# A change to a kernel

A Trainium2 kernel in raw Bass. Each change is traced through the code before it is run; then its result is given, and at the end why.

## The inputs

From the reference program:

~~~python
D_MODEL = 1024
BATCH = 1
SEQ = 256
DEPTH = 2
EPS = 1e-6
Q_BLOCK = 128
RET_HEADS = 4
RET_DK = 128
RET_DV = 256
RET_CHUNK = 128
DIFF_HEADS = 8
DIFF_DH = 64
MLA_HEADS = 16
MLA_Q_LORA = 256
MLA_KV_LORA = 128
MLA_NOPE = 64
MLA_ROPE = 32
MLA_V = 64
ROPE_THETA = 10000.0
REL_BUCKETS = 32
REL_MAX_DIST = 128
D_FF = 4 * D_MODEL
N_BRANCH = 3
RET_QK_W = RET_HEADS * RET_DK
RET_V_W = RET_HEADS * RET_DV
DIFF_QK_W = 2 * DIFF_HEADS * DIFF_DH
DIFF_V_W = DIFF_HEADS * 2 * DIFF_DH
MLA_QH = MLA_NOPE + MLA_ROPE
MLA_KVH = MLA_NOPE + MLA_V
MLA_V_W = MLA_HEADS * MLA_V
IN_SPLITS = (RET_QK_W, RET_QK_W, RET_V_W, RET_V_W,
             DIFF_QK_W, DIFF_QK_W, DIFF_V_W,
             MLA_Q_LORA, MLA_KV_LORA, MLA_ROPE,
             N_BRANCH * D_MODEL)
D_IN = sum(IN_SPLITS)
kernel_name = 'hybrid_gated_retention_diffattn_mla_block'
_drawn_inputs = setup_inputs
def setup_inputs(seed: int = 0) -> dict:
    key = jax.random.key(seed)
    ks = jax.random.split(key, 32)
    f32 = jnp.float32
    def w(k, shape, fan_in):
        return jax.random.normal(k, shape, f32) * fan_in ** -0.5
    def gain(k, shape):
        return 1.0 + 0.05 * jax.random.normal(k, shape, f32)
    L = DEPTH
    return {
        'x': jax.random.normal(ks[0], (BATCH, SEQ, D_MODEL), f32),
        'rel_bias': 0.5 * jax.random.normal(ks[1], (REL_BUCKETS, DIFF_HEADS), f32),
        'pre_mix_g': gain(ks[2], (L, D_MODEL)),
        'w_in': w(ks[3], (L, D_MODEL, D_IN), D_MODEL),
        'w_ret_o': w(ks[4], (L, RET_V_W, D_MODEL), RET_V_W),
        'lambda_q1': 0.1 * jax.random.normal(ks[5], (L, DIFF_DH), f32),
        'lambda_k1': 0.1 * jax.random.normal(ks[6], (L, DIFF_DH), f32),
        'lambda_q2': 0.1 * jax.random.normal(ks[7], (L, DIFF_DH), f32),
        'lambda_k2': 0.1 * jax.random.normal(ks[8], (L, DIFF_DH), f32),
        'diff_subln_g': gain(ks[9], (L, 2 * DIFF_DH)),
        'w_diff_o': w(ks[10], (L, DIFF_V_W, D_MODEL), DIFF_V_W),
        'mla_q_norm_g': gain(ks[11], (L, MLA_Q_LORA)),
        'w_mla_uq': w(ks[12], (L, MLA_Q_LORA, MLA_HEADS * MLA_QH), MLA_Q_LORA),
        'mla_kv_norm_g': gain(ks[13], (L, MLA_KV_LORA)),
        'w_mla_ukv': w(ks[14], (L, MLA_KV_LORA, MLA_HEADS * MLA_KVH), MLA_KV_LORA),
        'w_mla_o': w(ks[15], (L, MLA_V_W, D_MODEL), MLA_V_W),
        'w_out': w(ks[16], (L, D_MODEL, D_MODEL), D_MODEL),
        'post_mix_g': gain(ks[17], (L, D_MODEL)),
        'pre_mlp_g': gain(ks[18], (L, D_MODEL)),
        'w_up': w(ks[19], (L, D_MODEL, D_FF), D_MODEL),
        'w_down': w(ks[20], (L, D_FF, D_MODEL), D_FF),
        'post_mlp_g': gain(ks[21], (L, D_MODEL)),
    }
def setup_inputs(seed=0):
    import zlib
    import numpy as np
    out = dict(_drawn_inputs(seed))
    spreads = {}
    factors = {'mla_q_norm_g': 5.84, 'mla_kv_norm_g': 3.135}
    for name, (base, spread) in spreads.items():
        noise = np.random.default_rng([zlib.crc32(name.encode()), seed]).standard_normal(out[name].shape)
        drawn = base * np.exp(spread * noise) if base else spread * noise
        out[name] = __import__('jax').numpy.asarray(drawn.astype(out[name].dtype))
    for name, factor in factors.items():
        out[name] = (out[name] * factor).astype(out[name].dtype)
    return out
~~~

## The kernel

This version passes the check below. Parts that the changes do not touch are left out, as marked.

~~~python
import math
from contextlib import ExitStack
import numpy as np
import concourse.bass as bass
from concourse import mybir
F32 = mybir.dt.float32
F32R = mybir.dt.float32r
ALU = mybir.AluOpType
ACT = mybir.ActivationFunctionType
ENG = mybir.EngineType
P = 128
L, S, DM, FF = 2, 256, 1024, 4096
TT = S // P
KD = DM // P
EPS = 1e-6
RH, RDK, RDV = 4, 128, 256
DH, DD = 8, 64
MH, MN, MR, MV = 16, 64, 32, 64
MQ = MN + MR
QL, KVL = 256, 128
LAT = QL + KVL + MR
# ... lines 22 to 29 left out
K_ID = 0
# ... lines 31 to 33 left out
K_MC = K_RS + TT * RDK
K_MS = K_MC + TT * MR
# ... lines 36 to 40 left out
def weight_units():
    units = []
    def rows(name, col, n):
        units.extend((name, 2 * P * i, col, 2, n) for i in range(4))
    rows("w_in", C_LAT, LAT)
# ... lines 46 to 52 stand in the diff
        rows(name, col, 512)
        rows(name, col + 512, 512)
    for rows_half in range(2):
        for cols_half in range(2):
            units.extend(("w_out", 2 * P * (2 * rows_half + i), 512 * cols_half, 2, 512) for i in range(2))
# ... lines 58 to 65 left out
    down(7)
    return units
# ... lines 68 to 83 stand in the diff
    return n
N_GROUPS = _groups()
def group(first):
    return GROUPS[first][1]
# ... lines 88 to 117 left out
def build(nc, io):
    with ExitStack() as ctx:
        def sb(name, shape, dt=F32):
            return ctx.enter_context(nc.sbuf_tensor(name, shape, dt))
        def sem(name):
            return ctx.enter_context(nc.semaphore(name))
# ... lines 124 to 136 left out
        area_d = sb("area_d", [P, 8192])
        area_e = sb("area_e", [P, 6144])
        area_g = sb("area_g", [P, 2048])
        area_r = sb("area_r", [P, 2, 1024])
        qkT = sb("qkT", [MQ, 2 * S])
# ... lines 142 to 158 left out
        def view(area, first, shape):
            n = int(np.prod(shape))
# ... lines 161 to 168 stand in the diff
        merged = view(area_d, 4096, (TT, DM))
        tanh_g1 = view(area_d, 6144, (TT, DM))
        dqT = view(area_e, 0, (DH, S))
        dkT = view(area_e, 2048, (DH, S))
        dv_rows = view(area_e, 4096, (TT, DM))
        lat = view(area_e, 0, (TT, LAT))
        r_rows = view(area_e, 1024, (TT, RH, RDK))
# ... lines 176 to 181 stand in the diff
        rqT = area_r[:, 0, :].rearrange("p (h s) -> p h s", h=RH)
        rkT = area_r[:, 1, :].rearrange("p (h s) -> p h s", h=RH)
# ... lines 184 to 186 left out
        lat_junk = view(area_g, 0, (TT, QL + KVL))
        hid_hi = dT_hi[:, :, :].rearrange("p (b k) s -> p b k s", b=2)
        hid_lo = dT_lo[:, :, :].rearrange("p (b k) s -> p b k s", b=2)
        ident = const[:, K_ID:K_ID + P]
# ... lines 191 to 193 left out
        m_cos = const[:, K_MC:K_MC + TT * MR].rearrange("p (t n) -> p t n", t=TT)
        m_sin = const[:, K_MS:K_MS + TT * MR].rearrange("p (t n) -> p t n", t=TT)
        G = ctx.enter_context(nc.psum_tensor("G", [P, 2, TT, 512], F32))
        A = ctx.enter_context(nc.psum_tensor("A", [P, 4, 512], F32))
# ... lines 198 to 274 left out
        unit_used = sem("unit_used")
# ... lines 276 to 293 left out
        lat_rows_made = sem("lat_rows_made")
        lat_turned = sem("lat_turned")
# ... lines 296 to 310 stand in the diff
        exp_made = sem("exp_made")
        probs_made = sem("probs_made")
        probs_turned = sem("probs_turned")
        probsT_made = sem("probsT_made")
        mix_made = sem("mix_made")
# ... lines 316 to 337 left out
        def left_banks(n):
            first = next(f for f, (_, g) in GROUPS.items() if g == n)
            half = first % 8 // 4 ^ (U_DQ % 8 // 4)
            if first == U_LAT:
# ... lines 342 to 351 stand in the diff
            if U_RG <= first < U_RG + 8:
                return silu_made, half + 1
# ... lines 354 to 356 left out
            for i, base in enumerate((U_MLAO, U_DIFFO, U_RETO)):
# ... lines 358 to 365 left out
        def layer(l):
            with nc.Block() as block:
# ... lines 368 to 384 left out
                def _(pool):
                    steps = [0]
                    def settle(ins):
                        steps[0] += 1
                        ins.then_inc(pool_step, 1)
                        pool.wait_ge(pool_step, steps[0])
# ... lines 391 to 408 left out
                    def split(u):
                        _, _, _, kt, n = UNITS[u]
                        pool.wait_ge(hi_made, u + 1)
                        nc.gpsimd.tensor_tensor(w_lo[:, u % SLOTS, 0:kt * n], raw[:, u % SLOTS, 0:kt * n],
                                                f32(w_hi[:, u % SLOTS, 0:kt * n]), ALU.subtract).then_inc(pool_lo_made, 1)
                        pool.wait_ge(pool_lo_made, sum(p <= u for p in POOL_UNITS))
                    inverse_roots(SUMS[0:4])
# ... lines 416 to 425 stand in the diff
                        inverse_rms(J_HEAD + DH + k, 2, [(0, 2, RDV)])
                    inverse_roots(SUMS[4:8])
# ... lines 428 to 430 left out
                def _(act):
                    def split(u):
                        _, _, _, kt, n = UNITS[u]
                        act.wait_ge(raw_in[u % SLOTS], 16 * (u // SLOTS + 1))
                        if u >= SLOTS:
                            act.wait_ge(unit_used, u - SLOTS + 1)
                        nc.scalar.activation(w_hi[:, u % SLOTS, 0:kt * n], raw[:, u % SLOTS, 0:kt * n],
                                             ACT.Copy).then_inc(hi_made, 1)
                    def wait_group(first):
                        act.wait_ge(unit_used, first + GROUPS[first][0])
# ... lines 441 to 454 left out
                    def normed_hi(norm, t, b):
                        act.wait_ge(xn_turned, normed_by(norm, t, b))
                        nc.scalar.activation(hT_hi[:, 4 * b:4 * b + 4, t * P:(t + 1) * P],
                                             A[:, 2 * t + b, :].rearrange("p (k s) -> p k s", k=4),
                                             ACT.Copy).then_inc(h_hi_made, 1)
                    def before_mla(u):
                        if u == U_LAT + 4:
                            wait_group(U_LAT)
                            rows = G[:, group(U_LAT) % 2, :, 0:LAT]
                            for t in range(TT):
                                nc.scalar.activation(lat_junk[:, t, 0:QL], rows[:, t, 0:QL], ACT.Square,
                                                     accum_out=ss[:, J_LAT, t:t + 1])
                            for t in range(TT):
                                ins = nc.scalar.activation(lat_junk[:, t, QL:], rows[:, t, QL:QL + KVL], ACT.Square,
                                                           accum_out=ss[:, J_LAT, 2 + t:3 + t])
                            ins.then_inc(stats_made, 1)
# ... lines 471 to 476 stand in the diff
                                nc.scalar.activation(bT_hi[:, k, :], src, ACT.Copy,
                                                     scale=gl[:, g:g + 1]).then_inc(lat_hi_made, 1)
                        for i, first in enumerate((U_RQ, U_RK)):
                            if u == first + 4:
                                wait_group(first)
                                if i:
# ... lines 483 to 500 stand in the diff
                                nc.scalar.activation(area_r[:, i, :], A[:, 2:4, :].rearrange("p a b -> p (a b)"),
                                                     ACT.Copy).then_inc(r_cols_made, 1)
# ... lines 503 to 515 left out
                    def probs_cols(H):
                        J = mix_index(H)
# ... lines 518 to 523 left out
                    def mixed(H):
                        J, K = mix_index(H), head_index(H)
# ... lines 526 to 530 left out
                        if K is not None and K < DH:
# ... lines 532 to 542 left out
                            ins.then_inc(head_stats, 1)
                        if K is not None and K >= DH:
                            act.wait_ge(mix_made, J + 1)
                            for t in range(TT):
                                ins = nc.scalar.activation(junk[:, t * RDV:(t + 1) * RDV], A[:, 3, t * RDV:(t + 1) * RDV], ACT.Square,
                                                           accum_out=ss[:, J_HEAD + K, t:t + 1])
                            ins.then_inc(stats_made, 1)
                    def head_cols(H):
                        K = head_index(H)
                        if K is None:
                            return
                        act.wait_ge(head_turned, K + 1)
                        if K < DH:
                            nc.scalar.activation(dT_hi[:, K, :], A[:, 0, 0:S], ACT.Copy,
                                                 scale=gl[:, G_SUB:G_SUB + 1]).then_inc(head_hi, 1)
                        else:
                            r = K - DH
# ... lines 560 to 579 stand in the diff
                        for first, out in ((U_G2, tanh_g), (U_RG, rg_rows), (U_G1, tanh_g1), (U_G0, tanh_g)):
                            for half in range(2):
                                if u == first + 4 * half + 4:
# ... lines 583 to 585 left out
                                    if first == U_RG:
                                        act.wait_ge(mix_made, MH)
# ... lines 588 to 591 left out
                    def merged_cols(half):
                        act.wait_ge(merged_turned, half + 1)
                        nc.scalar.activation(hT_hi[:, 4 * half:4 * half + 4, :].rearrange("p k s -> p (k s)"),
                                             A[:, 2 * half:2 * half + 2, :].rearrange("p a b -> p (a b)"),
                                             ACT.Copy, scale=0.5).then_inc(merged_hi, 1)
                    def hidden(u):
                        for j in range(8):
# ... lines 599 to 604 left out
                            if j == 0 and u == U_UP[1] + 2:
                                act.wait_ge(hid_turned, 1)
                                nc.scalar.activation(hid_hi[:, 0, :, :].rearrange("p k s -> p (k s)"),
                                                     A[:, 0:2, :].rearrange("p a b -> p (a b)"),
                                                     ACT.Copy).then_inc(hid_hi_made, 1)
                            if j >= 1 and u == U_UP[j] + 5:
                                act.wait_ge(square_made, j + 1)
                                if j >= 2:
                                    act.wait_ge(unit_used, U_DN[j - 2] + 4)
                                nc.scalar.activation(hid_hi[:, j % 2, :, :].rearrange("p k s -> p (k s)"), square_h,
                                                     ACT.Copy).then_inc(hid_hi_made, 1)
# ... lines 616 to 623 left out
                    split(2)
                    normed_hi(PRE_MIX, 1, 0)
# ... lines 626 to 632 stand in the diff
                            split(u + 3)
                            before_mla(u)
                        attention(u)
                        gates(u)
                        if u == U_RETO:
                            act.dma_start(area_e[:, 2048:2048 + 4 * DM],
# ... lines 639 to 667 left out
                def _(dve):
                    steps, reads = [0], [0]
                    def settle(ins):
                        steps[0] += 1
                        ins.then_inc(dve_step, 1)
                        dve.wait_ge(dve_step, steps[0])
# ... lines 674 to 678 left out
                    def wait_group(first):
                        dve.wait_ge(unit_used, first + GROUPS[first][0])
# ... lines 681 to 709 left out
                    def rope(out, src, cos, sin, half, tmp):
                        nc.vector.tensor_tensor(out, src, cos, ALU.mult)
                        nc.vector.tensor_tensor(tmp[..., 0:half], src[..., half:], sin[..., 0:half], ALU.mult)
                        return nc.vector.tensor_tensor(tmp[..., half:], src[..., 0:half], sin[..., half:], ALU.mult)
                    def before_mla(u):
                        if u == U_LAT + 6:
# ... lines 716 to 719 left out
                            nc.vector.tensor_tensor(kpe_tmp[:, :, 0:MR], kpe_tmp[:, :, 0:MR], kpe_tmp[:, :, MR:2 * MR],
                                                    ALU.add).then_inc(kpe_made, 1)
                            for t in range(TT):
                                nc.vector.tensor_scalar(lat[:, t, 0:QL], lat[:, t, 0:QL], rstd[:, J_LAT, t:t + 1], None,
                                                        ALU.mult)
                                ins = nc.vector.tensor_scalar(lat[:, t, QL:QL + KVL], lat[:, t, QL:QL + KVL],
                                                              rstd[:, J_LAT, 2 + t:3 + t], None, ALU.mult)
                            ins.then_inc(lat_rows_made, 1)
# ... lines 728 to 734 left out
                        for i, first in enumerate((U_RQ, U_RK)):
                            if u == first + 4:
                                dve.wait_ge(r_copied, i + 1)
                                if i:
                                    dve.wait_ge(r_turned, 1)
                                cos = r_cos.rearrange("p t (h n) -> p t h n", h=1).broadcast_to([P, TT, RH, RDK])
# ... lines 741 to 759 stand in the diff
                        dve.wait_ge(scores_made, H + 1)
                        b = H % 2
                        if H >= MH + 2 * DH:
# ... lines 763 to 765 left out
                            if r >= 2:
                                dve.wait_ge(mix_made, MH + DH + r - 1)
# ... lines 768 to 782 left out
                    def probs_of(H):
                        J = mix_index(H)
# ... lines 785 to 806 left out
                    def pair_lo(H):
                        J = mix_index(H)
# ... lines 809 to 812 left out
                    def head_rows_of(H):
# ... lines 814 to 831 left out
                        ins.then_inc(head_rows, 1)
                    def head_cols(H):
                        K = head_index(H)
                        if K is None:
                            return
                        dve.wait_ge(head_hi, K + 1)
                        if K < DH:
                            nc.vector.scalar_tensor_tensor(dT_lo[:, K, :], A[:, 0, 0:S], gl[:, G_SUB:G_SUB + 1],
                                                           f32(dT_hi[:, K, :]), ALU.mult, ALU.subtract).then_inc(head_lo, 1)
                        else:
                            r = K - DH
                            nc.vector.scalar_tensor_tensor(
                                bT_lo[:, 2 * r:2 * r + 2, :].rearrange("p k s -> p (k s)"), A[:, 0, :], 0.5,
# ... lines 845 to 856 stand in the diff
                            pair_lo(s // 2 - 2)
                            head_cols(s // 2 - 3)
                    def evacuate(u):
                        for first, out in ((U_DQ, dqT), (U_DK, dkT)):
                            for half in range(2):
                                if u == first + 4 * half + 4:
                                    wait_group(first + 4 * half)
                                    nc.vector.tensor_copy(
                                        out[:, 4 * half:4 * half + 4, :].rearrange("p k s -> p (k s)"),
                                        G[:, group(first + 4 * half) % 2, :, :].rearrange("p a b -> p (a b)")
                                    ).then_inc(evacuated, 1)
                        for first, out in ((U_DV, dv_rows), (U_RV, rv_rows)):
                            for half in range(2):
# ... lines 870 to 876 stand in the diff
                            cols = slice(512 * half, 512 * half + 512)
                            if u == U_RG + 4 * half + 4:
                                first = U_RG + 4 * half
                                dve.wait_ge(tanh_made, tanh_index(first) + 1)
                                for t in range(TT):
                                    ins = nc.vector.scalar_tensor_tensor(rg_rows[:, t, cols], rg_rows[:, t, cols], 1.0,
                                                                         G[:, group(first) % 2, t, :], ALU.add, ALU.mult)
                                ins.then_inc(silu_made, 1)
                            for i, (first, gate, gate_first) in enumerate((
                                    (U_MLAO, tanh_g, U_G2), (U_DIFFO, tanh_g1, U_G1), (U_RETO, tanh_g, U_G0))):
                                if u == first + 4 * half + 4:
# ... lines 888 to 893 left out
                                    ins.then_inc(gated, 1)
# ... lines 895 to 975 left out
                def _(pe):
                    def three(out, stationary, moving, start, stop, check=False):
                        for i, (a, b) in enumerate(((0, 0), (0, 1), (1, 0))):
                            ins = nc.tensor.matmul(out, stationary[a], moving[b], start=start and i == 0,
                                                   stop=stop and i == 2, skip_group_check=check)
                        return ins
                    def tokens_stationary(u, first_tile, acts, outs, start, stop, tiles=range(TT)):
                        _, _, _, kt, n = UNITS[u]
                        pe.wait_ge(*lo_ready(u))
                        for kk in range(kt):
                            k = first_tile + kk
                            for t in tiles:
                                last = three(outs[t],
                                             (acts[0][:, k, t * P:(t + 1) * P], acts[1][:, k, t * P:(t + 1) * P]),
                                             (w_hi[:, u % SLOTS, kk * n:(kk + 1) * n],
                                              w_lo[:, u % SLOTS, kk * n:(kk + 1) * n]),
# ... lines 992 to 1006 stand in the diff
                        if n >= 2:
                            pe.wait_ge(*left_banks(n - 2))
# ... lines 1009 to 1031 stand in the diff
                                acts = acts_b
                            if U_DIFFO <= u < U_RETO:
                                acts = acts_d
                            tokens_stationary(u, 2 * i, acts, [pair[:, t, 0:n] for t in range(TT)], start, stop
                                              ).then_inc(unit_used, 1)
                    def latents():
                        for t in range(TT):
                            for i in range(4):
                                u = U_LAT + i
                                pe.wait_ge(h_lo_made, normed_by(PRE_MIX, t, i // 2))
                                last = tokens_stationary(u, 2 * i, acts_h, [G[:, 0, tt, 0:LAT] for tt in range(TT)],
                                                         i == 0, i == 3, [t])
                                if t == 1:
                                    last.then_inc(unit_used, 1)
                    def mixers_out():
# ... lines 1047 to 1058 left out
                        for t in range(TT):
                            for i in range(4):
# ... lines 1061 to 1063 left out
                                if t == 1:
                                    last.then_inc(unit_used, 1)
                                elif i % 2:
                                    last.then_inc(y_tile0, 1)
                    def norm_turn(norm, t, b):
                        pe.wait_ge(xn_made, normed_by(norm, t, b))
                        for k in range(4):
                            last = nc.tensor.transpose(A[:, 2 * t + b, k * P:(k + 1) * P],
                                                       xn[:, t, (4 * b + k) * P:(4 * b + k + 1) * P], ident)
                        last.then_inc(xn_turned, 1)
                    def before_mla(u):
                        if u == U_LAT + 7:
                            pe.wait_ge(lat_rows_made, 1)
                            for k in range(3):
                                for t in range(TT):
# ... lines 1079 to 1084 stand in the diff
                                pe.wait_ge(r_rows_made, i + 1)
                                if i:
                                    pe.wait_ge(r_cols_made, 1)
                                for h in range(RH):
                                    for t in range(TT):
                                        last = nc.tensor.transpose(
# ... lines 1091 to 1110 stand in the diff
                        if H >= 1:
                            pe.wait_ge(logits_made, H)
                        out = A[:, 1, :]
                        if H < MH:
                            pe.wait_ge(qk_cols_made, H + 1)
                            nc.tensor.matmul(out[:, 0:P], qkT[:, 0:P], qkT[:, S:S + P], start=True, stop=True)
                            last = nc.tensor.matmul(out[:, P:384], qkT[:, P:S], qkT[:, S:2 * S], start=True, stop=True)
                        elif H < MH + 2 * DH:
# ... lines 1119 to 1123 left out
                            last = nc.tensor.matmul(out[:, P:384], q[:, P:S], k, start=True, stop=True)
# ... lines 1125 to 1128 left out
                        last.then_inc(scores_made, 1)
                    def turn_probs(H):
                        J = mix_index(H)
# ... lines 1132 to 1142 left out
                    def mix(H):
                        J = mix_index(H)
# ... lines 1145 to 1168 left out
                        else:
# ... lines 1170 to 1180 left out
                            last = nc.tensor.matmul(out[:, RDV:2 * RDV], w[:, S:384], v1, start=False, stop=True)
                        last.then_inc(mix_made, 1)
                    def turn_head(H):
                        K = head_index(H)
# ... lines 1185 to 1193 stand in the diff
                                last = nc.tensor.transpose(A[:, 0, t * P:(t + 1) * P], orow[:, t * P:(t + 1) * P], ident)
                        else:
                            for f in range(RDV // P):
                                for t in range(TT):
                                    last = nc.tensor.transpose(A[:, 0, f * S + t * P:f * S + (t + 1) * P],
# ... lines 1199 to 1210 stand in the diff
                            scores(m)
                            turn_probs(m - 1)
                    def turn_merged(half):
# ... lines 1214 to 1216 left out
                        for k in range(4):
                            for t in range(TT):
                                at = (k % 2) * S + t * P
                                last = nc.tensor.transpose(A[:, 2 * half + k // 2, at:at + P],
                                                           merged[:, t, 512 * half + k * P:512 * half + (k + 1) * P],
                                                           ident)
                        last.then_inc(merged_turned, 1)
                    def hidden_turn():
                        pe.wait_ge(square_made, 1)
                        for c in range(4):
                            for t in range(TT):
                                last = nc.tensor.transpose(A[:, c // 2, (c % 2) * S + t * P:(c % 2) * S + (t + 1) * P],
                                                           square_h[:, t * 512 + c * P:t * 512 + (c + 1) * P], ident)
                        last.then_inc(hid_turned, 1)
                    def down(j, u, i, tiles=range(TT)):
                        half, pair = i // 2, i % 2
                        return tokens_stationary(u, 2 * pair, (hid_hi[:, j % 2, :, :], hid_lo[:, j % 2, :, :]),
                                                 [A[:, 2 * t + half, :] for t in range(TT)], j == 0 and pair == 0,
                                                 j == 7 and pair == 1, tiles)
                    pe.wait_ge(consts_in, 16)
                    for t in range(TT):
                        for b in range(2):
# ... lines 1239 to 1245 stand in the diff
                        if u == U_DIFFO:
                            pe.wait_ge(head_lo, DH)
                        if u == U_RETO:
                            pe.wait_ge(head_lo, DH + RH)
                        if u >= U_RQ:
# ... lines 1251 to 1256 left out
                    for t in range(TT):
                        for b in range(2):
                            norm_turn(PRE_MLP, t, b)
                        pair = take_pair(U_UP[0])
# ... lines 1261 to 1306 left out
        cos, sin = np.cos(angle), np.sin(angle)
# ... lines 1308 to 1322 left out
def lay_out(inputs):
    vec = {name: np.asarray(inputs[name]) for name in _SMALL}
    init = [[lambda_init(l), 1.0 - lambda_init(l)] for l in range(L)]
    cols = [vec[name].reshape(L, -1, P) for name in ("mla_q_norm_g", "mla_kv_norm_g", "diff_subln_g")]
    cols.append(np.zeros((L, 1, P), np.float32))
    cols.append(np.broadcast_to(np.array(init, np.float32)[:, :, None], (L, 2, P)))
    gains = np.ascontiguousarray(np.concatenate(cols, axis=1).transpose(2, 0, 1))
    lambdas = np.ascontiguousarray(np.stack([vec[f"lambda_{n}"] for n in ("q1", "k1", "q2", "k2")], axis=1
                                            ).reshape(4 * L, DD).T)
    next_pre_mix = np.concatenate([vec["pre_mix_g"][1:], vec["pre_mix_g"][:1]])
# ... lines 1333 to 1339 stand in the diff
    import concourse.bacc as bacc
    from concourse.bass_utils import run_bass_kernel_spmd
# ... lines 1342 to 1348 stand in the diff
    io["out"] = nc.dram_tensor("out", (1, S, DM), F32, kind="ExternalOutput").ap()
    build(nc, io)
    r = run_bass_kernel_spmd(nc, [arrays], core_ids=[0])
    return r.results[0]["out"]
~~~

## The check

Each version is built for the chip and then run in the instruction-level simulator with its race detector on. The run must end, and the outputs must be finite and agree with the reference within bounds. A version can fail by a data race, a semaphore race, a deadlock, NaN or inf, wrong values, a read of memory that it has not written, or a refusal by the build. The simulator fills memory that was never written with NaN and refuses most reads of bytes that still belong to an earlier tile. The race detector takes semaphore waits and drains, with what follows from them, as order. Queue order serves between TensorE's matmuls and transposes, except in the row-tile case below; on another engine it does not order a compute instruction's write after an earlier compute instruction's read, whatever the distance. It also counts as data races, when nothing orders them, two engines on one PSUM bank and 32-partition quadrant, reads included; two matmuls from different row tiles of one tiling mode into one bank and quadrant; and two Pool instructions in which different Q7 cores both read or both write the same 16 partitions, the cores being counted from each operand's start partition. A wait on an engine's compute instruction covers its earlier compute instructions. Most reads of SBUF or PSUM bytes last written under another tensor's name are refused, padding included.

## Change 1, to the kernel above

~~~diff
--- before.py
+++ after.py
@@ -46,7 +46,8 @@
     rows("w_in", C_RQ, 512)
     rows("w_in", C_RK, 512)
     units.extend(("w_mla_ukv", 0, 512 * m, 1, 512) for m in range(4))
-    units.extend(("w_mla_uq", 0, 4 * MQ * m, 2, 4 * MQ) for m in range(4))
+    units.extend(("w_mla_uq", 0, 512 * m, 2, 512) for m in range(2))
+    units.extend(("w_mla_uq", P * k, MH * MN, 1, MH * MR) for k in range(2))
     for name, col in (("w_in", C_DQ), ("w_in", C_DK), ("w_in", C_DV), ("w_in", C_G2), ("w_in", C_RV),
                       ("w_mla_o", 0), ("w_in", C_RG), ("w_in", C_G1), ("w_in", C_G0), ("w_diff_o", 0),
                       ("w_ret_o", 0)):
@@ -68,16 +69,17 @@
 UNITS = weight_units()
 NU = len(UNITS)
 SLOTS = 4
-U_LAT, U_RQ, U_RK, U_UKV, U_UQ = 0, 4, 8, 12, 16
+U_LAT, U_RQ, U_RK, U_UK, U_UV, U_UQ, U_UQR = 0, 4, 8, 12, 14, 16, 18
 U_DQ, U_DK, U_DV, U_G2, U_RV, U_MLAO, U_RG, U_G1, U_G0, U_DIFFO, U_RETO, U_WOUT = range(20, 116, 8)
 U_UP = [116] + [120 + 8 * (j - 1) for j in range(1, 8)]
 U_DN = [124 + 8 * j for j in range(7)] + [176]
 POOL_UNITS = (2, 3, U_UP[0] + 1)
+ATTENTION = U_DQ + 4
 assert NU == 180
 GROUPS = {}
 def _groups():
     n = 0
-    for first, units in [(U_LAT, 4), (U_RQ, 4), (U_RK, 4)] + [(u, 1) for u in range(U_UKV, U_DQ)] + \
+    for first, units in [(U_LAT, 4), (U_RQ, 4), (U_RK, 4)] + [(u, 1) for u in range(U_UK, U_UQR)] + [(U_UQR, 2)] + \
             [(u, 4) for u in range(U_DQ, U_UP[0], 4)] + [(u, 4) for u in U_UP]:
         GROUPS[first] = (units, n)
         n += 1
@@ -161,8 +163,8 @@
             flat = area[:, first:first + n]
             names = "abcd"[:len(shape)]
             return flat.rearrange(f"p ({' '.join(names)}) -> p {' '.join(names)}", **dict(zip(names, shape)))
-        q_rows = view(area_d, 0, (TT, MH, MQ))
-        k_rows = view(area_d, 3072, (TT, MH, MQ))
+        qkT_own = view(area_d, 0, (MH // 2, 2, S))
+        q_ropeT = view(area_d, 4096, (MH // 4, S))
         v_rows = view(area_d, 6144, (TT, MH, MV))
         rv_rows = view(area_d, 0, (TT, DM))
         rg_rows = view(area_d, 2048, (TT, DM))
@@ -176,6 +178,9 @@
         r_tmp = view(area_e, 2048, (TT, RH, RDK))
         kpe_tmp = view(area_e, 3072, (TT, 2 * MR))
         r_src = view(area_e, 4096, (TT, RH, RDK))
+        q_rope_rows = view(area_e, 1024, (TT, MH, MR))
+        q_rope_tmp = view(area_e, 2048, (TT, MH, MR))
+        q_rope_src = view(area_e, 4096, (TT, MH, MR))
         gain_rows = view(area_e, 2048, (4, DM))
         tanh_g = view(area_g, 0, (TT, DM))
         xn = view(area_g, 0, (TT, DM))
@@ -296,15 +301,15 @@
         lat_hi_made = sem("lat_hi_made")
         lat_lo_made = sem("lat_lo_made")
         kpe_made = sem("kpe_made")
-        kpe_spread = sem("kpe_spread")
         r_rows_made = sem("r_rows_made")
         r_copied = sem("r_copied")
         r_turned = sem("r_turned")
         r_cols_made = sem("r_cols_made")
-        kv_rows_made = sem("kv_rows_made")
-        q_copied = sem("q_copied")
-        q_rows_made = sem("q_rows_made")
-        qk_turned = sem("qk_turned")
+        mla_copied = sem("mla_copied")
+        q_rope_made = sem("q_rope_made")
+        q_rope_turned = sem("q_rope_turned")
+        q_rope_cols = sem("q_rope_cols")
+        k_rope_cols = sem("k_rope_cols")
         qk_cols_made = sem("qk_cols_made")
         scores_made = sem("scores_made")
         logits_made = sem("logits_made")
@@ -342,10 +347,8 @@
                 return lat_copied, 1
             if first in (U_RQ, U_RK):
                 return r_copied, 1 + (first == U_RK)
-            if U_UKV <= first < U_UQ:
-                return kv_rows_made, first - U_UKV + 1
-            if U_UQ <= first < U_DQ:
-                return q_copied, first - U_UQ + 1
+            if U_UK <= first < U_DQ:
+                return mla_copied, first - U_UK + 1
             for i, base in enumerate((U_DQ, U_DK, U_DV, U_RV)):
                 if base <= first < base + 8:
                     return evacuated, 2 * i + half + 1
@@ -416,10 +419,6 @@
                     split(2)
                     split(3)
                     inverse_rms(J_LAT, 4, [(0, 2, QL), (2, 2, KVL)])
-                    pool.wait_ge(kpe_made, 1)
-                    for t in range(TT):
-                        nc.gpsimd.tensor_copy(k_rows[:, t, :, MN:MQ],
-                                              kpe_tmp[:, t:t + 1, 0:MR].broadcast_to([P, MH, MR])).then_inc(kpe_spread, 1)
                     for k in range(DH):
                         inverse_rms(J_HEAD + k, 2, [(0, 2, 2 * DD)])
                     for k in range(RH):
@@ -471,6 +470,8 @@
                             nc.scalar.activation(lat[:, :, :], rows, ACT.Copy).then_inc(lat_copied, 1)
                         if u == U_LAT + 8:
                             act.wait_ge(lat_turned, 1)
+                            nc.scalar.activation(qkT[MN:MQ, S:2 * S], A[0:MR, 1, S:2 * S],
+                                                 ACT.Copy).then_inc(k_rope_cols, 1)
                             for k in range(3):
                                 g = G_Q + k if k < 2 else G_KV
                                 src = A[:, k // 2, (k % 2) * S:(k % 2 + 1) * S]
@@ -483,18 +484,29 @@
                                     act.wait_ge(r_rows_made, 1)
                                 nc.scalar.activation(r_src, G[:, group(first) % 2, :, :].rearrange(
                                     "p t (h n) -> p t h n", h=RH), ACT.Copy).then_inc(r_copied, 1)
-                        m = u - (U_UKV + 1)
-                        if 0 <= m < 4:
-                            wait_group(U_UKV + m)
-                            kv = G[:, group(U_UKV + m) % 2, :, :].rearrange("p t (h n) -> p t h n", h=4)
-                            nc.scalar.activation(k_rows[:, :, 4 * m:4 * m + 4, 0:MN], kv[:, :, :, 0:MN], ACT.Copy)
-                            nc.scalar.activation(v_rows[:, :, 4 * m:4 * m + 4, :], kv[:, :, :, MN:],
-                                                 ACT.Copy).then_inc(kv_rows_made, 1)
-                        m = u - (U_UQ + 1)
-                        if 0 <= m < 4:
-                            wait_group(U_UQ + m)
-                            q = G[:, group(U_UQ + m) % 2, :, 0:4 * MQ].rearrange("p t (h n) -> p t h n", h=4)
-                            nc.scalar.activation(q_rows[:, :, 4 * m:4 * m + 4, :], q, ACT.Copy).then_inc(q_copied, 1)
+                        for m in range(2):
+                            if u == U_UK + m + 1 or u == U_UQ + m + 1:
+                                wait_group(u - 1)
+                                i = int(u < U_UQ)
+                                nc.scalar.activation(
+                                    qkT_own[:, 4 * m:4 * m + 4, i, :],
+                                    G[:, group(u - 1) % 2, :, :].rearrange("p t n -> p (t n)").rearrange(
+                                        "p (c s) -> p c s", c=4), ACT.Copy).then_inc(mla_copied, 1)
+                            if u == U_UV + m + 1:
+                                wait_group(u - 1)
+                                nc.scalar.activation(
+                                    v_rows[:, :, 8 * m:8 * m + 8, :],
+                                    G[:, group(u - 1) % 2, :, :].rearrange("p t (h n) -> p t h n", h=8),
+                                    ACT.Copy).then_inc(mla_copied, 1)
+                        if u == U_UQR + 2:
+                            wait_group(U_UQR)
+                            act.wait_ge(r_rows_made, 2)
+                            nc.scalar.activation(q_rope_src, G[:, group(U_UQR) % 2, :, :].rearrange(
+                                "p t (h n) -> p t h n", h=MH), ACT.Copy).then_inc(mla_copied, 1)
+                        if u == U_DQ + 3:
+                            act.wait_ge(q_rope_turned, 1)
+                            nc.scalar.activation(q_ropeT, A[:, 0:2, :].rearrange("p a (g s) -> p (a g) s", g=2),
+                                                 ACT.Copy).then_inc(q_rope_cols, 1)
                         for i, at in enumerate((U_RQ + 8, U_RK + 9)):
                             if u == at:
                                 act.wait_ge(r_turned, i + 1)
@@ -560,20 +572,30 @@
                             act.wait_ge(unit_used, U_MLAO + 8)
                             nc.scalar.activation(bT_hi[:, 2 * r:2 * r + 2, :].rearrange("p k s -> p (k s)"), A[:, 0, :],
                                                  ACT.Copy, scale=0.5).then_inc(head_hi, 1)
+                    def qk_cols(h):
+                        if h >= MH:
+                            return
+                        if h == 0:
+                            act.wait_ge(mla_copied, 7)
+                            act.wait_ge(q_rope_cols, 1)
+                            act.wait_ge(k_rope_cols, 1)
+                        else:
+                            act.wait_ge(scores_made, h)
+                        own, rope = MN * (h % 2), MR * (h % 4)
+                        nc.scalar.activation(qkT[0:MN, :], qkT_own[own:own + MN, h // 2, :, :].rearrange(
+                            "p i s -> p (i s)"), ACT.Copy)
+                        nc.scalar.activation(qkT[MN:MQ, 0:S], q_ropeT[rope:rope + MR, h // 4, :],
+                                             ACT.Copy).then_inc(qk_cols_made, 1)
                     def attention(u):
-                        s = u - U_DQ
+                        s = u - ATTENTION
                         if s < 0:
                             return
                         m = s // 2
                         if s % 2 == 0:
+                            qk_cols(m)
                             exps(m - 1)
                             probs_cols(m - 2)
                         else:
-                            if m < MH:
-                                act.wait_ge(qk_turned, m + 1)
-                                if m >= 1:
-                                    act.wait_ge(scores_made, m)
-                                nc.scalar.activation(qkT[:, :], A[0:MQ, 0, :], ACT.Copy).then_inc(qk_cols_made, 1)
                             mixed(m - 2)
                             head_cols(m - 3)
                     def gates(u):
@@ -626,7 +648,7 @@
                     normed_hi(PRE_MIX, 1, 1)
                     split(3)
                     for u in range(1, U_WOUT + 5):
-                        if u in (U_RQ + 4, U_RK + 4) or U_UKV < u <= U_DQ:
+                        if u in (U_RQ + 4, U_RK + 4) or U_UK < u <= U_DQ:
                             before_mla(u)
                             split(u + 3)
                         else:
@@ -741,19 +763,14 @@
                                 sin = r_sin.rearrange("p t (h n) -> p t h n", h=1).broadcast_to([P, TT, RH, RDK])
                                 settle(rope(r_rows, r_src, cos, sin, RDK // 2, r_tmp))
                                 nc.vector.tensor_tensor(r_rows, r_rows, r_tmp, ALU.add).then_inc(r_rows_made, 1)
-                        m = u - (U_UQ + 1)
-                        if 0 <= m < 4:
-                            dve.wait_ge(q_copied, m + 1)
-                            q = q_rows[:, :, 4 * m:4 * m + 4, MN:MQ]
-                            cos = m_cos.rearrange("p t (h n) -> p t h n", h=1).broadcast_to([P, TT, 4, MR])
-                            sin = m_sin.rearrange("p t (h n) -> p t h n", h=1).broadcast_to([P, TT, 4, MR])
-                            a, b = r_rows[:, :, :, 0:MR], r_rows[:, :, :, MR:2 * MR]
-                            if m == 0:
-                                dve.wait_ge(r_turned, 2)
-                            settle(rope(a, q, cos, sin, MR // 2, b))
-                            ins = nc.vector.tensor_tensor(q, a, b, ALU.add)
-                            ins.then_inc(q_rows_made, 1)
-                            dve.wait_ge(q_rows_made, m + 1)
+                        if u == U_UQR + 2:
+                            dve.wait_ge(mla_copied, 7)
+                            dve.wait_ge(r_turned, 2)
+                            cos = m_cos.rearrange("p t (h n) -> p t h n", h=1).broadcast_to([P, TT, MH, MR])
+                            sin = m_sin.rearrange("p t (h n) -> p t h n", h=1).broadcast_to([P, TT, MH, MR])
+                            settle(rope(q_rope_rows, q_rope_src, cos, sin, MR // 2, q_rope_tmp))
+                            nc.vector.tensor_tensor(q_rope_rows, q_rope_rows, q_rope_tmp,
+                                                    ALU.add).then_inc(q_rope_made, 1)
                     def logits_of(H):
                         if not 0 <= H < N_HEADS:
                             return
@@ -845,12 +862,12 @@
                                 f32(bT_hi[:, 2 * r:2 * r + 2, :]).rearrange("p k s -> p (k s)"),
                                 ALU.mult, ALU.subtract).then_inc(head_lo, 1)
                     def attention_first(u):
-                        s = u - U_DQ
+                        s = u - ATTENTION
                         if s >= 0 and s % 2 == 0:
                             logits_of(s // 2 - 1)
                             head_rows_of(s // 2 - 3)
                     def attention_then(u):
-                        s = u - U_DQ
+                        s = u - ATTENTION
                         if s >= 0 and s % 2 == 0:
                             probs_of(s // 2 - 1)
                         if s >= 0 and s % 2 == 1:
@@ -870,7 +887,9 @@
                                 if u == first + 4 * half + 4:
                                     wait_group(first + 4 * half)
                                     if first == U_RV:
-                                        dve.wait_ge(mix_made, MH)
+                                        dve.wait_ge(qk_cols_made, MH)
+                                    if first == U_DQ:
+                                        dve.wait_ge(q_rope_turned, 1)
                                     nc.vector.tensor_copy(out[:, :, 512 * half:512 * half + 512],
                                                           G[:, group(first + 4 * half) % 2, :, :]).then_inc(evacuated, 1)
                         for half in range(2):
@@ -992,15 +1011,16 @@
                                              start and kk == 0, stop and kk == kt - 1)
                         return last
                     def weights_stationary(u, first_tile, acts, out, start, stop):
+                        kt = UNITS[u][3]
                         pe.wait_ge(*lo_ready(u))
                         for c in range(4):
-                            for kk in range(2):
+                            for kk in range(kt):
                                 k = first_tile + kk
                                 at = kk * 512 + c * P
                                 last = three(out[:, c, :],
                                              (w_hi[:, u % SLOTS, at:at + P], w_lo[:, u % SLOTS, at:at + P]),
                                              (acts[0][:, k, :], acts[1][:, k, :]),
-                                             start and kk == 0 and c % 2 == 0, stop and kk == 1, check=True)
+                                             start and kk == 0 and c % 2 == 0, stop and kk == kt - 1, check=True)
                         last.then_inc(unit_used, 1)
                     def take_pair(first):
                         n = group(first)
@@ -1009,23 +1029,21 @@
                         return G[:, n % 2, :, :]
                     acts_h, acts_b, acts_d = (hT_hi, hT_lo), (bT_hi, bT_lo), (dT_hi, dT_lo)
                     def gemm(u):
-                        if u < U_UKV or U_DQ <= u:
-                            first, i = u - u % 4, u % 4
-                        else:
-                            first, i = u, 0
-                        pair = take_pair(first) if u == first else G[:, group(first) % 2, :, :]
+                        first = u if U_UK <= u < U_UQR else u - u % 4 if u < U_UK or U_DQ <= u else U_UQR
+                        i = u - first
+                        pair = take_pair(u) if i == 0 else G[:, group(first) % 2, :, :]
+                        cols = pair.rearrange("p t n -> p (t n)").rearrange("p (c s) -> p c s", c=4)
                         n = UNITS[u][4]
-                        start, stop = u == first, u == first + GROUPS[first][0] - 1
-                        if U_UKV <= u < U_UQ:
-                            tokens_stationary(u, 2, acts_b, [pair[:, t, 0:n] for t in range(TT)], True, True
-                                              ).then_inc(unit_used, 1)
-                        elif U_UQ <= u < U_DQ:
-                            tokens_stationary(u, 0, acts_b, [pair[:, t, 0:n] for t in range(TT)], True, True
-                                              ).then_inc(unit_used, 1)
+                        start, stop = i == 0, i == GROUPS[first][0] - 1
+                        if U_UK <= u < U_UV:
+                            weights_stationary(u, 2, acts_b, cols, True, True)
+                        elif U_UQ <= u < U_UQR:
+                            weights_stationary(u, 0, acts_b, cols, True, True)
+                        elif U_UV <= u < U_DQ:
+                            tokens_stationary(u, 2 if u < U_UQ else i, acts_b, [pair[:, t, 0:n] for t in range(TT)],
+                                              start, stop).then_inc(unit_used, 1)
                         elif U_DQ <= u < U_DV or u >= U_UP[0]:
-                            weights_stationary(u, 2 * i, acts_h,
-                                               pair.rearrange("p t n -> p (t n)").rearrange("p (c s) -> p c s", c=4),
-                                               start, stop)
+                            weights_stationary(u, 2 * i, acts_h, cols, start, stop)
                         else:
                             acts = acts_h
                             if U_MLAO <= u < U_RG or U_RETO <= u < U_WOUT:
@@ -1079,6 +1097,9 @@
                                     last = nc.tensor.transpose(
                                         A[:, k // 2, (k % 2) * S + t * P:(k % 2) * S + (t + 1) * P],
                                         lat[:, t, k * P:(k + 1) * P], ident)
+                            for t in range(TT):
+                                last = nc.tensor.transpose(A[0:MR, 1, S + t * P:S + (t + 1) * P], kpe_tmp[:, t, 0:MR],
+                                                           ident)
                             last.then_inc(lat_turned, 1)
                         for i, at in enumerate((U_RQ + 7, U_RK + 8)):
                             if u == at:
@@ -1091,20 +1112,14 @@
                                             A[:, 2 + h // 2, (h % 2) * S + t * P:(h % 2) * S + (t + 1) * P],
                                             r_rows[:, t, h, :], ident)
                                 last.then_inc(r_turned, 1)
-                    def turn_qk(h):
-                        if h >= MH:
-                            return
-                        if h == 0:
-                            pe.wait_ge(kpe_spread, TT)
-                            pe.wait_ge(kv_rows_made, 4)
-                        else:
-                            pe.wait_ge(qk_cols_made, h)
-                        pe.wait_ge(q_rows_made, h // 4 + 1)
-                        for i, rows in enumerate((q_rows, k_rows)):
+                    def turn_q_rope():
+                        pe.wait_ge(q_rope_made, 1)
+                        rows = q_rope_rows.rearrange("p t h n -> p t (h n)")
+                        for g in range(MH // 4):
                             for t in range(TT):
-                                last = nc.tensor.transpose(A[0:MQ, 0, i * S + t * P:i * S + (t + 1) * P],
-                                                           rows[:, t, h, :], ident)
-                        last.then_inc(qk_turned, 1)
+                                last = nc.tensor.transpose(A[:, g // 2, (g % 2) * S + t * P:(g % 2) * S + (t + 1) * P],
+                                                           rows[:, t, g * P:(g + 1) * P], ident)
+                        last.then_inc(q_rope_turned, 1)
                     def scores(H):
                         if not 0 <= H < N_HEADS:
                             return
@@ -1185,9 +1200,7 @@
                         if K is None:
                             return
                         pe.wait_ge(head_rows, K + 1)
-                        if K == 0:
-                            pe.wait_ge(qk_cols_made, MH)
-                        else:
+                        if K >= 1:
                             pe.wait_ge(head_lo, K)
                         if K < DH:
                             for t in range(TT):
@@ -1199,12 +1212,13 @@
                                                                orow[:, t * RDV + f * P:t * RDV + (f + 1) * P], ident)
                         last.then_inc(head_turned, 1)
                     def attention(u):
-                        s = u - U_DQ
+                        s = u - ATTENTION
+                        if u == U_DQ + 2:
+                            turn_q_rope()
                         if s < 0:
                             return
                         m = s // 2
                         if s % 2 == 0:
-                            turn_qk(m)
                             mix(m - 2)
                             turn_head(m - 3)
                         else:
@@ -1239,7 +1253,7 @@
                             norm_turn(PRE_MIX, t, b)
                     latents()
                     for u in range(U_LAT, U_WOUT):
-                        if u == U_UKV:
+                        if u == U_UK:
                             pe.wait_ge(lat_lo_made, 3)
                         if u == U_MLAO:
                             pe.wait_ge(pair_lo_made, MH // 2)
@@ -1333,7 +1347,12 @@
     gain_rows = np.ascontiguousarray(np.stack([vec["post_mix_g"], vec["post_mlp_g"], vec["pre_mlp_g"], next_pre_mix],
                                               axis=1).reshape(L, 4 * DM))
     return {"gains": gains, "lambdas": lambdas, "gain_rows": gain_rows}
-_INS = ["x", "rel_bias", "w_in", "w_ret_o", "w_diff_o", "w_mla_uq", "w_mla_ukv", "w_mla_o", "w_out", "w_up", "w_down"]
+def heads_apart(inputs):
+    ukv = np.asarray(inputs["w_mla_ukv"]).reshape(L, KVL, MH, 2, MN).transpose(0, 1, 3, 2, 4).reshape(L, KVL, -1)
+    uq = np.asarray(inputs["w_mla_uq"]).reshape(L, QL, MH, MQ)
+    uq = np.concatenate([uq[..., :MN].reshape(L, QL, -1), uq[..., MN:].reshape(L, QL, -1)], axis=2)
+    return {"w_mla_ukv": np.ascontiguousarray(ukv), "w_mla_uq": uq}
+_INS = ["x", "rel_bias", "w_in", "w_ret_o", "w_diff_o", "w_mla_o", "w_out", "w_up", "w_down"]
 _SMALL = ["pre_mix_g", "post_mix_g", "pre_mlp_g", "post_mlp_g", "mla_q_norm_g", "mla_kv_norm_g", "diff_subln_g",
           "lambda_q1", "lambda_k1", "lambda_q2", "lambda_k2"]
 def kernel(**inputs):
@@ -1342,7 +1361,7 @@
     nc = bacc.Bacc("TRN2", target_bir_lowering=False, num_devices=1)
     arrays, io = {}, {}
     for name, a in [(n, np.ascontiguousarray(inputs[n])) for n in _INS] + list(shape_constants().items()) + list(
-            lay_out(inputs).items()):
+            lay_out(inputs).items()) + list(heads_apart(inputs).items()):
         arrays[f"in_{name}"] = a
         io[name] = nc.dram_tensor(f"in_{name}", a.shape, mybir.dt.from_np(a.dtype), kind="ExternalInput").ap()
     io["line"] = nc.dram_tensor("line", (COPIES, DH, LINE), F32, kind="Internal").ap()
~~~

### Trace

1. Hunks in order.
- Weight units: `w_mla_uq` becomes two 512-wide units and two 1-row-tile rope units, so NU stays 180.
- Constants: `ATTENTION = U_DQ + 4`, with a two-unit group for U_UQR.
- Views: `qkT_own` at area_d 0..4096, `q_ropeT` at 4096..5120; `q_rope_rows/tmp/src` in area_e at 1024, 2048, 4096.
- Semaphores: five removed, five added; `left_banks` uses `mla_copied`.
- Pool: the key-rope spread is removed.
- ACT: K rope columns, MLA evacuations, `q_rope_src`, `q_ropeT`, `qk_cols`; `attention` is shifted.
- DVE: one Q rope pass; attention is shifted; the waits of `evacuate` change.
- PE: `weights_stationary` takes kt, `gemm` is rerouted, `turn_q_rope` replaces `turn_qk`, a wait in `turn_head` is dropped, attention is shifted.
- Host: `heads_apart` permutes two weights.

2. Units and group indices. U_UK=12,13; U_UV=14,15; U_UQ=16,17; U_UQR=18,19. `_groups` gives six single groups and one pair. `left_banks` returns `mla_copied` at 1..6 and, for first=18, 18-12+1=7. ACT increments at u=13,14 (K), 15,16 (V), 17,18 (Q), 20 (rope): seven in that order. The counts agree.

3. Shapes. `qkT_own[:, 4m:4m+4, i, :]` takes 4 x 256 columns from a pair of 1024 floats. Unit columns 512m hold 8 heads of 64, so chunk h//2 carries two heads at partitions 0 and 64, as `own = MN * (h % 2)` reads them. The rope width is 16*32=512; transposed group g carries four heads at 32-partition steps, matching `rope = MR * (h % 4)` and `h // 4`. The host reshape (KVL, MH, 2, 64) to (2, MH, 64) puts all K columns before all V columns. In U_UQR the units use stationary tiles 0 and 1 by `i`, with start on i=0 and stop on i=1. The arithmetic holds.

4. Start partitions of the new ACT copies are 0, 64, 32 and 96, with spans of 32 or 64. Inputs and outputs are fp32 in SBUF or PSUM. The K rope transpose goes to A[0:32, bank 1, 256:512], next to latent tile 2 in columns 0:256, so nothing overlaps.

5. Is `q_rope_src` written over a live `r_src`? Both lie at 4096. `act.wait_ge(r_rows_made, 2)` stands before the copy, and that increment follows the settled rope that read `r_src`. DVE waits `r_turned` 2 before writing `q_rope_rows` over `r_rows`, and that PE event itself follows `r_rows_made` 2, so the last read of `r_tmp` is complete too.

6. The added `if first == U_DQ:` sits inside the loop over `((U_DV, dv_rows), (U_RV, rv_rows))`, so it never fires. Does dqT then overwrite `q_rope_rows`? Half 0 at u=24 writes area_e 0..1024, below it. Half 1 at u=28 writes 1024..2048 and waits through `wait_group(24)` for unit_used 28. The PE instruction giving that increment comes after `turn_q_rope` at u=22, and a wait on a compute instruction covers earlier compute instructions of its engine. The dead line costs no order.

7. PSUM banks 0 and 1: `turn_q_rope` at u=22 writes them, ACT reads them at u=23 and increments `q_rope_cols`. `scores(0)` at s=1, u=25, waits `qk_cols_made` 1, which follows ACT's own wait on `q_rope_cols`. Bank 0 needs no `qk_cols_made` wait in `turn_head` any more, since `qk_cols` now reads SBUF.

8. rv_rows overwrites `qkT_own` at u=56 after `qk_cols_made` 16. ACT issues `qk_cols(15)` at m=15, s=30, u=54; it needs scores_made 15, from `scores(14)` at s=29, u=53. All of that precedes u=56, and `mla_copied` and the rope waits are met by u=23.

9. What does the shift of four units do to the unchanged deadlines? At u=60 PE waits `pair_lo_made, MH // 2`. DVE's `pair_lo(15)` comes at m=17, odd s=35, u=59; its PE inputs (`mix(15)`, s=34) come at u=58. That one is met, with one unit to spare.

10. Next deadline: `if u == U_DIFFO: pe.wait_ge(head_lo, DH)`, with U_DIFFO=92. Diff scores occupy H=16..31, so the eighth diff head needs score index 31, the second of its pair. The bodies of `head_index` and `mix_index` are left out, but the printed branches (`H < MH + 2 * DH`, `K < DH`, `r = K - DH`) fix that eight diff heads come from sixteen score steps, before the retention ones. PE's `turn_head(m - 3)` reaches H=31 at m=34, s=68, u=24+68=92. Before the change it was u=20+68=88.

11. Order inside PE's iteration 92: the waits for U_MLAO, U_DIFFO and U_RETO come directly after the loop head. The call of `attention` is in the omitted lines after `if u >= U_RQ:`; nothing stands ahead of the waits that could issue `turn_head(31)`. Iteration 91 has s=67, m=33, an odd step, which only does scores and `turn_probs`; iteration 90 turned H=30.

12. Can `head_lo` reach 8 anyway? DVE increments it in `head_cols` after `dve.wait_ge(head_hi, K + 1)`; ACT increments `head_hi` after `act.wait_ge(head_turned, K + 1)`; PE increments `head_turned` only in `turn_head`. With K=7 still unturned, `head_turned` stops at 7 and `head_lo` at 7. PE waits for 8 before it can issue the transpose that leads to 8. That is a closed cycle in each layer, on every schedule.

13. The same shape recurs at u=100: `head_lo, DH + RH` is 12, while H=35 turns at m=38, s=76, u=100. It would be a second deadlock behind the first.

14. Ranking. No certain race, illegal operand or wrong index is seen in the new rope path, and it runs long before u=92. PE, blocked at u=92 in layer 0, likely leaves ACT waiting on `head_turned` and DVE on `head_hi`. The forecast is a hang: the shift to `ATTENTION = U_DQ + 4` puts the eighth diff head's transpose in the very iteration whose opening wait demands its result.

Verdict before the run: it deadlocks (chance of passing: 4 in 100).

### Result

The version deadlocked.

~~~text
DeadlockException: Deadlock detected!
simulate(): machine quiescent with 22 timeline(s) still parked — deadlock:
  core 0 I-1148: parked on SemWait { wait: SyncWait { sync_type: semaphore, id: 128, ant_name: Some("stats_made"), wait_mode: sem_ge_imm, wait_value: Some(10), wait_reg: None }, receive_overhead_ns: 35 }
  core 0 I-1891: parked on SemWait { wait: SyncWait { sync_type: semaphore, id: 121, ant_name: Some("unit_used"), wait_mode: sem_ge_imm, wait_value: Some(93), wait_reg: None }, receive_overhead_ns: 8 }
[cut]
~~~

## Trying a fix

Steps 10 to 13 found it. `unit_used` 93 is what `gemm(92)` would supply; PE stops at `head_lo` 8. `stats_made` 10 is likely Pool waiting for a retention head. The message is cut. With `ATTENTION = U_DQ + 2`, columns finish at 91 and 99, before both waits.

~~~diff
--- before.py
+++ after.py
@@ -75,5 +75,5 @@
 U_DN = [124 + 8 * j for j in range(7)] + [176]
 POOL_UNITS = (2, 3, U_UP[0] + 1)
-ATTENTION = U_DQ + 4
+ATTENTION = U_DQ + 2
 assert NU == 180
 GROUPS = {}
@@ -504,5 +504,5 @@
                             nc.scalar.activation(q_rope_src, G[:, group(U_UQR) % 2, :, :].rearrange(
                                 "p t (h n) -> p t h n", h=MH), ACT.Copy).then_inc(mla_copied, 1)
-                        if u == U_DQ + 3:
+                        if u == U_DQ + 2:
                             act.wait_ge(q_rope_turned, 1)
                             nc.scalar.activation(q_ropeT, A[:, 0:2, :].rearrange("p a (g s) -> p (a g) s", g=2),
~~~

PE turns the eighth diff head at 90 and the last retention head at 98; ACT and DVE finish them at 91 and 99. ACT now copies `q_ropeT` at 22, before `qk_cols(0)` in the same iteration, and waits only for `turn_q_rope` of PE iteration 22, whose weights are split earlier. `scores(0)` follows at 23. The remaining risk is a race or, hidden so far by the hang, wrong values in the new rope path. A pass is likely. Chance of passing: 83 in 100.

The patched version passed the check.

The run confirms that both `head_lo` waits are met, and it bears out the rope path with the shorter offset; the patched version was not run on a chip. The patch cures the fault. It gives up two of the four iterations of delay and has ACT copy `q_ropeT` in the iteration in which PE turns it. The two hunks were not tested apart. The dead `if first == U_DQ:` line of step 6 stays and could be removed.

## Why change 1 failed

The rule is the code's own semaphore order: a queue that opens an iteration with a wait must already have issued, in an earlier iteration, those of its own instructions that the awaited count depends on. Before the change, s = u - 20 put the turn of H = 31 at 88 and that of H = 35 at 96, ahead of the fixed waits. A chip would hang too, an unsatisfiable set of waits being what the Trainium skill's hang guide lists (not run).

The trace in hindsight. The forecast was right, by the real cause. Steps 10 to 12 decided it.

Step 14 is false in "leaves ACT waiting on `head_turned`": at u = 93 `split(u + 3)` precedes `attention(u)` and asks for `unit_used` 96 - 4 + 1 = 93, so ACT stops there first. Its "DVE on `head_hi`" rested on left-out lines and is false too: at u = 93 DVE's `split(96)` comes first and asks for `hi_made` 97. Step 11 rested partly on them for the place of PE's `attention` call; the result agrees with it. Its "iteration 90 turned H=30" is false by step 10's own reading: only the second of a diff pair yields a K, so `turn_head(30)` returns at `if K is None`. Had H = 30 been the eighth turn, at u = 90, the wait at 92 could have been met. Step 4's "spans of 32 or 64" leaves out the new ACT copies into `qkT_own`, `v_rows`, `q_rope_src` and `q_ropeT`, which span all 128 partitions from partition 0; this does not touch the verdict.

Step 13's second deadlock, 24 + 76 = 100, is real in the code; the patched version lacks it, turning that head at 98. The passing run also supports the rope path of steps 3 to 8, with the shorter offset.

To carry over. When a software-pipelined stage is moved later by some iterations, recompute the iteration of its last item against every unchanged fixed-iteration wait on the queues that the item passes through, and check whether the wait stands before an instruction that its count depends on.
